# A change to a kernel

A Trainium2 kernel in Tile. Each change is traced through the code before it is run; then its result is given, and at the end why.

## The inputs

From the reference program:

~~~python
D_MODEL = 1024
BATCH = 1
SEQ = 2048
DEPTH = 1
D_MIX = D_MODEL
HEAD_DIM = 64
ATTN_WIDTH = D_MIX // 2
ATTN_HEADS = ATTN_WIDTH // HEAD_DIM
CONV_DIM = D_MIX - ATTN_WIDTH
CONV_GROUPS = 8
CONV_K = 3
D_FF = 2816
BLOCK_Q = 128
EPS = 1e-6
N_MOD = 6
IN_SPLITS = (ATTN_WIDTH, 2 * ATTN_WIDTH, 3 * ATTN_WIDTH, 3 * ATTN_WIDTH + ATTN_HEADS,
             3 * ATTN_WIDTH + ATTN_HEADS + CONV_DIM, 3 * ATTN_WIDTH + ATTN_HEADS + 2 * CONV_DIM)
D_IN = 3 * ATTN_WIDTH + ATTN_HEADS + 3 * CONV_DIM
kernel_name = "hymba_fox_shortconv_convffn_adaln"
_drawn_inputs = setup_inputs
def setup_inputs(seed: int = 0) -> dict:
    key = jax.random.key(seed)
    ks = jax.random.split(key, 16)
    f32 = jnp.float32
    nrm = lambda k, shape, std: jax.random.normal(k, shape, f32) * std
    return {
        "x": nrm(ks[0], (BATCH, SEQ, D_MODEL), 1.0),
        "c": nrm(ks[1], (BATCH, D_MODEL), 1.0),
        "w_ada": nrm(ks[2], (DEPTH, D_MODEL, N_MOD * D_MODEL), 0.5 * D_MODEL ** -0.5),
        "b_ada": nrm(ks[3], (DEPTH, N_MOD * D_MODEL), 0.02),
        "norm1_g": 1.0 + nrm(ks[4], (DEPTH, D_MODEL), 0.02),
        "w_in": nrm(ks[5], (DEPTH, D_MODEL, D_IN), D_MODEL ** -0.5),
        "b_forget": jax.random.uniform(ks[6], (DEPTH, ATTN_HEADS), f32, 1.0, 4.0),
        "q_norm_g": 1.0 + nrm(ks[7], (DEPTH, HEAD_DIM), 0.02),
        "k_norm_g": 1.0 + nrm(ks[8], (DEPTH, HEAD_DIM), 0.02),
        "conv_mix_w": nrm(ks[9], (DEPTH, CONV_K, CONV_DIM), CONV_K ** -0.5),
        "w_out": nrm(ks[10], (DEPTH, D_MIX, D_MODEL), D_MIX ** -0.5),
        "norm2_g": 1.0 + nrm(ks[11], (DEPTH, D_MODEL), 0.02),
        "w_up": nrm(ks[12], (DEPTH, D_MODEL, 2 * D_FF), D_MODEL ** -0.5),
        "ffn_conv_w": nrm(ks[13], (DEPTH, CONV_K, 2 * D_FF), CONV_K ** -0.5),
        "w_down": nrm(ks[14], (DEPTH, D_FF, D_MODEL), D_FF ** -0.5),
    }
def setup_inputs(seed=0):
    import zlib
    import numpy as np
    out = dict(_drawn_inputs(seed))
    spreads = {}
    factors = {'norm1_g': 6.038,
     'q_norm_g': 200.0,
     'k_norm_g': 200.0,
     'norm2_g': 63.172,
     'b_forget': 57.136}
    for name, (base, spread) in spreads.items():
        noise = np.random.default_rng([zlib.crc32(name.encode()), seed]).standard_normal(out[name].shape)
        drawn = base * np.exp(spread * noise) if base else spread * noise
        out[name] = __import__('jax').numpy.asarray(drawn.astype(out[name].dtype))
    for name, factor in factors.items():
        out[name] = (out[name] * factor).astype(out[name].dtype)
    return out
~~~

## The kernel

This version passes the check below. Parts that the changes do not touch are left out, as marked.

~~~python
from contextlib import ExitStack
from itertools import chain
import concourse.bass as bass
import concourse.tile as tile
from concourse import mybir
from concourse.masks import make_identity
from concourse._compat import with_exitstack
F32 = mybir.dt.float32
F32R = mybir.dt.float32r
F16 = mybir.dt.float16
BF16 = mybir.dt.bfloat16
I32 = mybir.dt.int32
AF = mybir.ActivationFunctionType
ALU = mybir.AluOpType
AX = mybir.AxisListType
PSUM = bass.MemoryType.PSUM
DRAM = bass.MemoryType.DRAM
P = 128
S = 2048
D = 1024
H = 8
DH = 64
AW = 512
CD = 512
DFF = 2816
NT = S // P
KD = D // P
# ... lines 28 to 32 left out
WU = (NT + 1) * P
WB = 9
# ... lines 35 to 38 left out
LINES = 528
NTEMP = 7
@with_exitstack
def kernel_body(
# ... lines 43 to 46 left out
    w_ada: bass.AP,
    b_ada: bass.AP,
    norm1_g: bass.AP,
    w_in: bass.AP,
    b_forget: bass.AP,
# ... lines 52 to 60 left out
):
    nc = tc.nc
    V, A, G, T = nc.vector, nc.scalar, nc.gpsimd, nc.tensor
    x, c, out = x[0], c[0:1], out[0]
    w_ada, b_ada, w_in, w_out, w_up, w_down = w_ada[0], b_ada[0:1], w_in[0], w_out[0], w_up[0], w_down[0]
    b_forget, ffn_conv_w, conv_mix_w = b_forget[0:1], ffn_conv_w[0], conv_mix_w[0]
    const = ctx.enter_context(tc.tile_pool(name="const", bufs=1))
    edge = ctx.enter_context(tc.tile_pool(name="edge", bufs=1, side="right"))
    edge.tile([P, 120], F32, name="edge")
    dram = ctx.enter_context(tc.tile_pool(name="dram", bufs=1, space=DRAM))
# ... lines 71 to 74 left out
    v_sc = dram.tile([S, AW], F32, name="v_sc")
    v16_sc = dram.tile([4, S, 2, P], F16, name="v16_sc")
    nf_sc = dram.tile([H, S], F32, name="nf_sc")
    m_at = [dram.tile([P, S], F32, name=f"m_at{i}") for i in range(4)]
    m_cv = [dram.tile([P, S], F32, name=f"m_cv{i}") for i in range(4)]
    x1_sc = [dram.tile([P, D], F32, name=f"x1_sc{i}") for i in range(NT)]
    y_op = {n: [dram.tile([P, D], F32, name=f"y_{n}_{j}") for j in range(NJ)] for n in ("b11", "b21", "b22", "t1", "t2", "t3", "t4")}
    w_sc = [dram.tile([P, 2 * D], F32, name=f"w_sc{j}") for j in range(NJ)]
    up_sc = [dram.tile([P, 7 * D], F16, name=f"up_sc{i}") for i in range(NPAIR)]
# ... lines 84 to 87 left out
    ones = const.tile([P, P], F32, name="ones")
    V.memset(ones, 1.0)
    maskb = const.tile([P, P], BF16, name="maskb")
    V.memset(maskb, 0.0)
    G.affine_select(out=maskb, in_=maskb, pattern=[[-1, P]], compare_op=ALU.is_ge, fill=NEG, base=0, channel_multiplier=1)
    cst = const.tile([P, P], F32, name="cst")
    g2n = const.tile([P, KD], F32, name="g2n")
    fcw = const.tile([P, 132], F32, name="fcw")
    a1 = const.tile([P, KD], F32, name="a1")
    sh1 = const.tile([P, KD], F32, name="sh1")
    a2 = const.tile([P, KD], F32, name="a2")
    sh2 = const.tile([P, KD], F32, name="sh2")
    cact = const.tile([P, KD], F32, name="cact")
# ... lines 101 to 103 left out
    gates = const.tile([P, 2 * D], F32, name="gates")
    halo = const.tile([P, 2 * NPAIR, 2], F32, name="halo")
    G.memset(halo, 0.0)
    bf_b = const.tile([P, H], F32, name="bf_b")
    fg = const.tile([P, H, NT], F32, name="fg")
    vmax = const.tile([P, NT], F32, name="vmax")
# ... lines 110 to 115 left out
        yield V.tensor_scalar(b, v.bitcast(I32), 1, None, op0=ALU.logical_shift_right)
# ... lines 117 to 122 left out
    def rsqrt(*args):
        for _ in rsqrt_steps(*args):
            pass
    def pool_copy(dst, src):
        G.tensor_scalar(dst, src, 1.0, 0.0, op0=ALU.mult, op1=ALU.add)
    K = tc.keep_in_program_order
    def mm3(acc, ah, al, bh, bl, first, last, pin=True):
        for a, b, st, sp in ((ah, bh, first, False), (ah, bl, False, False), (al, bh, False, last)):
            ins = T.matmul(acc, lhsT=a, rhs=b, start=st, stop=sp)
            if pin:
                K(ins)
    st = ExitStack()
    end = ctx.enter_context(ExitStack())
    with ExitStack() as ph:
        wpool = ph.enter_context(tc.tile_pool(name="wpool", bufs=8))
        ps_t = ph.enter_context(tc.tile_pool(name="ps_t", bufs=2, space=PSUM))
        ps_m = ph.enter_context(tc.tile_pool(name="ps_m", bufs=6, space=PSUM))
        h_hi = [[None] * 4 for _ in range(KD)]
        h_lo = [[None] * 4 for _ in range(KD)]
        def alloc_h(pool, chunks):
            for k in range(KD):
                for i in chunks:
                    t = pool.tile([P, 1024], F16, name=f"h{k}_{i}")
                    h_hi[k][i], h_lo[k][i] = t[:, 0:512], t[:, 512:1024]
        scales = wpool.tile([P, 8], F32, name="scales", bufs=1)
        rh = scales[:, 0:1]
        def power_of_two(pool, m, s, top):
            n = m.shape[1]
            pt = pool.tile([P, 512], F32, tag="tr", name="pt")
            K(T.transpose(pt[0:n, 0:P], m, ident))
            top = top[0:n, 0:n]
            K(V.tensor_reduce(top[:, 0:1], pt[0:n, 0:P], axis=AX.X, op=ALU.max))
            K(V.tensor_scalar(top, ident[0:n, 0:n], top[:, 0:1], None, op0=ALU.mult))
            yield
            pt = pool.tile([P, 512], F32, tag="tr", name="pt")
            K(T.matmul(pt[:, 0:n], lhsT=ones[0:n, :], rhs=top, start=True, stop=True))
# ... lines 159 to 163 left out
        def unscale(rw, both, inv):
            V.tensor_tensor(both, rw, rh, op=ALU.mult)
            V.reciprocal(inv, both)
        junk_w = wpool.tile([P, LINES], BF16, name="junk_w", bufs=1)
        def weigh(raw, n, at):
            A.activation(junk_w[:, 0:n], raw, AF.Abs, accum_out=at)
        def scaled_split(pair, raw, scale):
            hi, lo = pair
            A.activation(hi, raw, AF.Copy, scale=scale)
            V.scalar_tensor_tensor(lo, raw, scale, hi, op0=ALU.mult, op1=ALU.subtract)
        def weight_group(srcs, shape, tag, at_once=1):
            n = len(srcs)
            g = wpool.tile([P, 16], F32, tag="group", name="group", bufs=3)
            rw, both, inv, eps, m, top = g[:, 0:1], g[:, 1:2], g[:, 2:3], g[:, 3:4], g[:, 4:5], g[:, 5:6]
            sums = g[:, 8 : 8 + n]
            raws, pairs = [], []
            def steps():
                for src in srcs:
                    raws.append(wpool.tile([P, LINES], F32, tag="wr", name="wr")[:, 0:512])
                    nc.sync.dma_start(raws[-1].rearrange("p (k n) -> p k n", n=shape[-1]) if len(shape) == 3 else raws[-1], src)
                yield
                for i, raw in enumerate(raws):
                    weigh(raw, 512, sums[:, i : i + 1])
                    if i % 2:
                        yield
                V.tensor_reduce(m, sums, axis=AX.X, op=ALU.max)
                chain = power_of_two(ps_t, m, rw, top)
                next(chain)
                yield
                yield
                next(chain, None)
                unscale(rw, both, inv)
                V.scalar_tensor_tensor(eps, both, EPS, both, op0=ALU.mult, op1=ALU.mult)
                yield
                for n, raw in enumerate(raws, 1):
                    t = wpool.tile([P, 2 * LINES], F16, tag=tag, name=tag)
                    pair = t[:, 0:512], t[:, 512:1024]
                    scaled_split(pair, raw, rw)
                    pairs.append([p.rearrange("p (k n) -> p k n", n=shape[-1]) if len(shape) == 3 else p for p in pair])
# ... lines 203 to 206 left out
            return pairs, (inv, eps), steps()
        def columns_of(col, tag):
            return weight_group([w_in[k * P : (k + 1) * P, col : col + AW] for k in range(KD)], [P, AW], tag)
        def conv_group(j):
            return weight_group(
                [
                    w_in[hf * 512 : (hf + 1) * 512, col + j * P : col + (j + 1) * P].rearrange("(k p) n -> p k n", p=P)
                    for col in (3 * AW + H, 3 * AW + H + 2 * CD, 3 * AW + H + CD) for hf in range(2)
                ],
                [P, 4, P], ("wh", "wl")[j % 2], 2 if j else 1,
            )
        with ExitStack() as pa:
            ap = pa.enter_context(tc.tile_pool(name="ap", bufs=1, side="right"))
            wap = tc.tile_pool(name="wap", bufs=4)
            wap_pool = wap.__enter__()
            sm = ap.tile([P, P], F32, name="sm")
            sm2 = ap.tile([P, P], F32, name="sm2")
            sm3 = ap.tile([P, P], F32, name="sm3")
            V.memset(sm, 0.0)
            V.memset(sm3, 0.0)
            rows = lambda v: v.rearrange("a (r k) -> (a r) k", k=P)
            nc.sync.dma_start(sm[64:72, :], rows(c))
            nc.sync.dma_start(sm[0:48, :], rows(b_ada))
            nc.sync.dma_start(sm[48:56, :], rows(norm1_g))
            x_t = []
            hap = tc.tile_pool(name="ha", bufs=1, side="right")
            ha = hap.__enter__()
            hf0 = [ha.tile([P, 512], F32, name=f"hf{k}") for k in range(KD)]
            h0 = [[ha.tile([P, 512], F32R, name=f"h{e}{k}") for e in "hl"] for k in range(KD)]
            wsum = ap.tile([P, KD], F32, name="wsum")
            wv16 = []
            def load_x(ch):
                for i in range(4 * ch, 4 * ch + 4):
                    x_t.append(ap.tile([P, D], F32, tag="x", name="x_t", bufs=8))
                    nc.sync.dma_start(x_t[i], x[i * P : (i + 1) * P, :])
            load_x(0)
            pt = ps_t.tile([P, 512], F32, tag="tr", name="pt")
            T.transpose(pt[:, 0:P], sm, ident)
            V.tensor_copy(cst[:, 0:72], pt[:, 0:72])
            cc = cst[:, 64:72]
            ce = ap.tile([P, KD], F32, name="ce")
            A.activation(ce, cc, AF.Exp, scale=-1.0)
            V.tensor_scalar(ce, ce, 1.0, None, op0=ALU.add)
            V.reciprocal(ce, ce)
            V.tensor_tensor(cact, cc, ce, op=ALU.mult)
# ... lines 252 to 315 stand in the diff
                    pool_copy(h_hi[k][ch], hf32)
                    K(V.tensor_tensor(h_lo[k][ch], hf32, h_hi[k][ch], op=ALU.subtract))
                    return
                K(A.activation(h0[k][0], hf32, AF.Copy))
                return lambda: K(V.tensor_tensor(h0[k][1], hf32, h0[k][0].bitcast(F32), op=ALU.subtract))
            def value_products(pv, ch, t, k):
                ah, al = [h[:, t * P : (t + 1) * P] for h in ((h_hi[k][ch], h_lo[k][ch]) if ch else h0[k])]
                for n in range(2):
                    bh, bl = [w[:, n * 260 : (n + 1) * 260] for w in (wv16 if ch else wv)[k]]
                    mm3(pv[n][:, 0:260], ah, al, bh, bl, k == 0, k == KD - 1)
            hs = scales[:, 2:4]
            hm = scales[:, 4:6]
            htop = scales[:, 6:8]
            def first_scales():
                t, u = [ap.tile([P, KD], F32, tag=n, name="abs") for n in ("abs_a", "abs_s")]
                for src, dst in ((a1, t), (sh1, u)):
                    K(V.tensor_scalar(dst, src, -1.0, None, op0=ALU.mult))
                    K(V.tensor_tensor(dst, dst, src, op=ALU.max))
                K(V.scalar_tensor_tensor(t, t, 32.0, u, op0=ALU.mult, op1=ALU.add))
                K(V.tensor_reduce(hm[:, 0:1], t, axis=AX.X, op=ALU.max))
                K(V.tensor_reduce(hm[:, 1:2], wsum, axis=AX.X, op=ALU.max))
                yield
                chain = power_of_two(ps_t, hm, hs, htop)
                next(chain)
                yield
                next(chain, None)
                K(V.tensor_copy(rh, hs[:, 0:1]))
                K(V.tensor_scalar(a1, a1, rh, None, op0=ALU.mult))
                K(V.tensor_scalar(sh1, sh1, rh, None, op0=ALU.mult))
                yield
                for k in range(KD):
                    t = ap.tile([P, 2 * LINES], F16, tag="wv", name="wv16", bufs=8)
                    pair = t[:, 0 : AW + H], t[:, LINES : LINES + AW + H]
                    scaled_split(pair, rv[k], hs[:, 1:2])
                    wv16.append(pair)
                    if k == 3:
                        yield
                unscale(hs[:, 1:2], hm[:, 0:1], hm[:, 1:2])
                yield
            def pin(norms):
                for ins in norms:
# ... lines 357 to 388 stand in the diff
                for j in range(2):
                    nc.sync.dma_start(sm3[84 + i : 85 + i, j * DH : (j + 1) * DH], g)
            fr = rows(ffn_conv_w)
            nc.sync.dma_start(sm2, fr[0:P, :])
            nc.sync.dma_start(sm3[86:90, :], fr[P:132, :])
            for ch in range(4):
                if ch == 2:
                    load_x(3)
                    for g, col in ((0, 2 * D), (1, 5 * D)):
                        nc.sync.dma_start(gates[:, g * D : (g + 1) * D], b_ada[0, col : col + D].partition_broadcast(P))
                for t in range(4):
                    i = ch * 4 + t
                    if (ch, t) == (2, 1):
                        pin(normalize(3))
                    if i < 3:
                        pv = early[i]
                    else:
                        pv = [ps_m.tile([P, 512], F32, tag="mm", name="pv") for _ in range(2)]
                        for k in range(KD):
# ... lines 408 to 427 stand in the diff
                    if i == 5:
                        hap.__exit__(None, None, None)
                        alloc_h(ph.enter_context(tc.tile_pool(name="hc", bufs=1)), (2, 3))
                    if i == 4:
                        w_k, u_k, group = columns_of(AW, "wh")
                    if i >= 4:
                        next(group)
                    if i >= 12:
                        next(group)
            pt = ps_t.tile([P, 512], F32, tag="tr", name="pt")
            T.transpose(pt[:, 0:P], sm3, ident)
            T.transpose(pt[:, P : 2 * P], sm2, ident)
            V.tensor_copy(cst[:, 72:90], pt[:, 72:90])
            V.tensor_copy(g2n, pt[:, 56:64])
            V.tensor_copy(fcw[:, 0:P], pt[:, P : 2 * P])
            V.tensor_copy(fcw[:, P:132], pt[:, 86:90])
            V.tensor_scalar(gq[:, 0:1], cst[:, 84:85], 0.125, None, op0=ALU.mult)
            V.tensor_copy(gq[:, 1:2], cst[:, 85:86])
        bp = ph.enter_context(tc.tile_pool(name="bp", bufs=2))
        loads = tc.tile_pool(name="lp", bufs=1, side="right")
        lp = loads.__enter__()
        n = [P, P]
        f2 = fg.rearrange("p h t -> p (h t)")
        e_ = bp.tile(n, F32, tag="e_", name="e_", bufs=1)
        s_ = bp.tile(n, F32, tag="s_", name="s_", bufs=1)
        p_ = bp.tile(n, F32, tag="p_", name="p_", bufs=1)
        V.tensor_scalar(e_, f2, -1.0, None, op0=ALU.mult)
        V.tensor_tensor(e_, e_, f2, op=ALU.max)
        A.activation(e_, e_, AF.Exp, scale=-1.0)
        V.tensor_scalar(s_, e_, 2.0, None, op0=ALU.add)
        V.reciprocal(s_, s_)
        V.tensor_tensor(s_, s_, e_, op=ALU.mult)
        V.tensor_tensor(e_, s_, s_, op=ALU.mult)
        V.tensor_scalar(p_, e_, 1.0 / 17, None, op0=ALU.mult)
        for m in range(7, 0, -1):
            V.scalar_tensor_tensor(p_, p_, 1.0 / (2 * m + 1), e_, op0=ALU.add, op1=ALU.mult)
        V.scalar_tensor_tensor(p_, p_, 1.0, s_, op0=ALU.add, op1=ALU.mult)
        V.tensor_scalar(e_, f2, 0.0, None, op0=ALU.min)
        V.scalar_tensor_tensor(f2, p_, -2.0, e_, op0=ALU.mult, op1=ALU.add)
        tri = bp.tile(n, F32, tag="p_", name="tri", bufs=1)
        G.affine_select(out=tri, in_=ones, pattern=[[1, P]], compare_op=ALU.is_ge, fill=0.0, base=0, channel_multiplier=-1)
        blk = bp.tile([P, H, NT], F32, tag="s_", name="blk", bufs=1)
        G.affine_select(
            out=blk, in_=ones.rearrange("p (h t) -> p h t", h=H), pattern=[[-NT, H], [0, NT]],
            compare_op=ALU.is_ge, fill=0.0, base=0, channel_multiplier=1,
        )
        G.affine_select(
            out=blk, in_=blk, pattern=[[NT, H], [1, NT]], compare_op=ALU.is_gt, fill=0.0, base=0, channel_multiplier=-1,
        )
        G.affine_select(
            out=blk, in_=blk, pattern=[[NT, H], [0, NT]], compare_op=ALU.is_ge, fill=0.0, base=NT - 1,
# ... lines 479 to 481 left out
        def running_sum():
            pc = ps_t.tile([P, 512], F32, tag="tr", name="pc")
            K(T.matmul(pc[:, 0:P], lhsT=f2, rhs=tri, start=True, stop=True))
            V.tensor_copy(cum, pc[:, 0:P])
        def running_offset():
            po = ps_t.tile([P, 512], F32, tag="tr", name="po")
            K(T.matmul(po[:, 0:1], lhsT=blk.rearrange("p h t -> p (h t)"), rhs=cum[:, P - 1 : P], start=True, stop=True))
# ... lines 489 to 494 left out
        def largest_gains():
            pt = ps_t.tile([P, 512], F32, tag="tr", name="pt")
            K(T.transpose(pt[0:2, 0:P], gq, ident))
            V.tensor_reduce(gm[:, 0:1], pt[0:2, 0:P], axis=AX.X, op=ALU.max, apply_absolute_value=True)
            V.tensor_scalar(gm, ident[0:2, 0:2], gm[:, 0:1], 8.0, op0=ALU.mult, op1=ALU.mult)
        def gain_scales():
            pt = ps_t.tile([P, 512], F32, tag="tr", name="pt")
            K(T.matmul(pt[:, 0:2], lhsT=ones[0:2, :], rhs=gm, start=True, stop=True))
# ... lines 503 to 513 left out
        def largest_value():
            vm = bp.tile([P, 1], F32, name="vm", bufs=1)
            V.tensor_reduce(vm, vmax, axis=AX.X, op=ALU.max)
            pt = ps_t.tile([P, 512], F32, tag="tr", name="pt")
            K(T.transpose(pt[0:1, 0:P], vm, ident))
            V.tensor_reduce(vr, pt[0:1, 0:P], axis=AX.X, op=ALU.max)
        def value_scale():
            pt = ps_t.tile([P, 512], F32, tag="tr", name="pt")
            K(T.matmul(pt[:, 0:1], lhsT=ones[0:1, :], rhs=vr, start=True, stop=True))
# ... lines 523 to 528 left out
        def value_tile(i):
            vt = bp.tile([P, AW], F32, tag="tf", name="vt")
            nc.sync.dma_start(vt, v_sc[i * P : (i + 1) * P, :])
            def split():
                vo = bp.tile([P, H, P], F16, tag="th", name="vo")
                v3 = vt.rearrange("p (h d) -> p h d", d=DH)
                A.activation(vo[:, :, 0:DH], v3, AF.Copy, scale=vs)
                V.scalar_tensor_tensor(vo[:, :, DH:P], v3, vs, vo[:, :, 0:DH], op0=ALU.mult, op1=ALU.subtract)
# ... lines 537 to 542 left out
        def value_tiles(i):
            if splits:
                splits.pop()()
            if i < NT:
                splits.append(value_tile(i))
        def project(w, units, col, gain, dst_hi, dst_lo, hooks, lull, group):
            def finish(i, qn):
                pt = ps_t.tile([P, 512], F32, tag="tr", name="pt")
                for j in range(4):
                    K(T.transpose(
# ... lines 553 to 557 left out
                A.activation(tf, pt, AF.Copy, scale=gain)
                pool_copy(th, tf)
                V.tensor_tensor(tl, tf, th, op=ALU.subtract)
# ... lines 561 to 563 left out
            for i in range(NT):
                ch, t = divmod(i, 4)
                acc = ps_m.tile([P, 512], F32, tag="mm", name="acc")
                for k in range(KD):
                    ah, al = h_hi[k][ch][:, t * P : (t + 1) * P], h_lo[k][ch][:, t * P : (t + 1) * P]
                    mm3(acc, ah, al, w[k][0], w[k][1], k == 0, k == KD - 1)
                    if k == 3 and lull[0] <= i < lull[1]:
                        magnitudes()
                    if k == MID and len(normed) == 3:
                        finish(*normed.pop(0))
                next(group)
                a3 = acc.rearrange("p (h d) -> p h d", d=DH)
                sq = bp.tile([P, 512], F32, tag="z", name="sq")
                A.activation(sq, acc, AF.Square)
                r = bp.tile([P, 16], F32, tag="r", name="r")[:, 0:H]
                V.tensor_reduce(r, sq.rearrange("p (h d) -> p h d", d=DH), axis=AX.X, op=ALU.add)
                V.tensor_scalar(r, r, 1.0 / DH, units[1], op0=ALU.mult, op1=ALU.add)
                rsqrt(bp, r, H, "rq")
                qn = bp.tile([P, H, DH], F32, tag="qn", name="qn", bufs=4)
                V.tensor_tensor(qn, a3, r.unsqueeze(2).broadcast_to([P, H, DH]), op=ALU.mult)
                normed.append((i, qn))
# ... lines 585 to 590 left out
            def finish_last():
                finish(*normed.pop(0))
# ... lines 593 to 595 left out
        def load_ada(m):
            col, q = (3, 4, 2, 5)[m // 4] * D, m % 4
            wms = [lp.tile([P, 256], F32, tag="wm", name="wm", bufs=16) for _ in range(KD)]
            for k, wm in enumerate(wms):
                nc.sync.dma_start(wm, w_ada[k * P : (k + 1) * P, col + q * 256 : col + (q + 1) * 256])
            return col, q, wms
        def modulate(col, q, wms):
            acc = bp.tile([P, 256], F32, tag="mo", name="mo", bufs=2)
            for k, wm in enumerate(wms):
                if k == 0:
                    V.tensor_scalar(acc, wm, cact[:, 0:1], None, op0=ALU.mult)
                else:
                    V.scalar_tensor_tensor(acc, wm, cact[:, k : k + 1], acc, op0=ALU.mult, op1=ALU.add)
            def columns():
                pm = ps_t.tile([P, 512], F32, tag="tr", name="pm")
                for u in range(2):
                    K(T.matmul(
                        pm[:, u : u + 1], lhsT=acc[:, u * P : (u + 1) * P], rhs=ones[:, 0:1], start=True, stop=True
                    ))
                j = q * 2
                if col == 3 * D:
# ... lines 617 to 622 left out
            def rows():
                o = (0 if col == 2 * D else D) + q * 256
                pm = ps_t.tile([P, 512], F32, tag="tr", name="pm")
                K(T.matmul(pm[:, 0:256], lhsT=ones, rhs=acc, start=True, stop=True))
                V.tensor_tensor(gates[:, o : o + 256], pm[:, 0:256], gates[:, o : o + 256], op=ALU.add)
            return columns if col in (3 * D, 4 * D) else rows
        pieces, ahead = [], []
        def piece():
            if pieces:
                pieces.pop(0)()
            if ahead:
                pieces.append(modulate(*ahead.pop(0)))
            if taken[1] < 16:
                ahead.append(load_ada(taken[1]))
# ... lines 637 to 640 left out
        def magnitudes():
            while len(up_tiles) == 3 or seen[0] == 88 and up_tiles:
                n, t = up_tiles.pop(0)
                K(A.activation(t, t, AF.Abs, accum_out=l1[:, n : n + 1]))
            if seen[0] < 88:
# ... lines 646 to 649 left out
                up_tiles.append((n, t))
                seen[0] += 1
        def down_sums():
            todo = []
            def load(j):
                ab = [lp.tile([P, D], F32, tag="wd", name="wd", bufs=4) for _ in range(2)]
                for e, w in enumerate(ab):
                    K(nc.sync.dma_start(w, w_down[(2 * j + e) * P : (2 * j + e + 1) * P, :]))
                todo.append(ab)
            def keep(j, n, src0, src1, op):
                t = lp.tile([P, 512], F32, tag="ws", name="ws", bufs=6)
                K(V.tensor_tensor(t, src0, src1, op=op))
                kept.append(lambda: K(nc.sync.dma_start(w_sc[j][:, n * 512 : (n + 1) * 512], t)))
                return t
            ws = bp.tile([P, 2 * NJ], F32, name="wsum", bufs=1)
            junk = bp.tile([P, D], BF16, name="junk", bufs=1)
# ... lines 666 to 668 left out
            for j in range(NJ):
                if j + 1 < NJ:
                    load(j + 1)
                while kept:
                    kept.pop(0)()
                wide = todo.pop(0)
                (a11, a21), (a12, a22) = [[w[:, 0:512], w[:, 512:1024]] for w in wide]
                s1 = keep(j, 0, a21, a22, ALU.add)
                yield
                keep(j, 2, a11, a21, ALU.subtract)
                s2 = keep(j, 1, s1, a11, ALU.subtract)
                yield
                keep(j, 3, a12, s2, ALU.subtract)
                for e in range(2):
                    w = wide.pop(0)
                    K(A.activation(junk, w, AF.Abs, accum_out=ws[:, 2 * j + e : 2 * j + e + 1]))
                yield
            K(V.tensor_reduce(bf_b[:, 0:1], ws, axis=AX.X, op=ALU.max))
            while True:
                while kept:
                    kept.pop(0)()
                yield
        wsums = down_sums()
        def up_scales():
            m = bp.tile([P, 2], F32, name="m", bufs=1)
            t, u = [bp.tile([P, KD], F32, tag=n, name="abs", bufs=1) for n in ("p_", "s_")]
# ... lines 695 to 698 left out
            V.tensor_reduce(m[:, 0:1], t, axis=AX.X, op=ALU.max)
            V.tensor_reduce(m[:, 1:2], l1, axis=AX.X, op=ALU.max)
            yield
            pt = ps_t.tile([P, 512], F32, tag="tr", name="pt")
            K(T.transpose(pt[0:2, 0:P], m, ident))
            V.tensor_reduce(gm[:, 0:1], pt[0:2, 0:P], axis=AX.X, op=ALU.max)
            V.tensor_scalar(gm, ident[0:2, 0:2], gm[:, 0:1], None, op0=ALU.mult)
            yield
            pt = ps_t.tile([P, 512], F32, tag="tr", name="pt")
            K(T.matmul(pt[:, 0:2], lhsT=ones[0:2, :], rhs=gm, start=True, stop=True))
# ... lines 709 to 720 left out
        w_q, u_q, group = columns_of(0, "wl")
        last_k = project(w_k, u_k, AW, gq[:, 1:2], k_hi, k_lo, {0: largest_gains, 1: gain_scales, 3: running_sum, 4: running_offset, 7: largest_value, 9: value_scale}, (0, 13), group)
        convs = [conv_group(0)]
        last_q = project(w_q, u_q, 0, gq[:, 0:1], q_hi, q_lo, {0: last_k, 1: last_k, 2: last_k, 3: piece, 6: piece, 9: piece, 12: piece, 15: piece}, (2, 15), convs[0][2])
        def load_head(h):
            pr, r0 = h // 2, (h % 2) * DH
            r1 = r0 + DH
            tiles, steps = [], []
            load = lambda *a: steps.append(lambda: nc.sync.dma_start(*a))
            for tag, srcs in (("kh", (k_hi,)), ("qs", (q_hi, q_lo)), ("kl", (k_lo,))):
                t = sp.tile([P, S], F16, tag=tag, name=tag)
                for n, src in enumerate(srcs):
                    load(t[n * DH : (n + 1) * DH, :], src[r0:r1, pr, :])
                tiles.append(t)
            t = sp.tile([P, S], F32, tag="nf", name="nf")
            load(t, nf_sc[h].partition_broadcast(P))
            for k in (tiles[0], tiles[2]):
                steps.append(lambda k=k: K(G.tensor_scalar(k[DH:P, :], k[0:DH, :], 1.0, 0.0, op0=ALU.mult, op1=ALU.add)))
            return (*tiles, t), steps
        for j in range(4):
            w, (inv, _), _ = convs[j]
            w = {name: w[2 * n : 2 * n + 2] for n, name in enumerate("xcb")}
            if j < 3:
                convs.append(conv_group(j + 1))
            zp = None
            for ch in range(4):
                if j == 3 and ch == 2:
                    loads.__exit__(None, None, None)
                    sp = st.enter_context(tc.tile_pool(name="sp", bufs=2, side="right"))
                    head, steps = load_head(0)
                    for step in steps:
                        step()
                pr = {}
                for name in ("x", "c", "b"):
                    pr[name] = ps_m.tile([P, 512], F32, tag="mm", name="pr")
                    for k in range(KD):
                        wh, wl = w[name][k // 4]
                        mm3(pr[name], wh[:, k % 4, :], wl[:, k % 4, :], h_hi[k][ch], h_lo[k][ch], k == 0, k == KD - 1)
                        if (j, ch, k) == (0, 0, MID):
                            last_q()
                    if j < 3 or (ch, name) == (0, "x"):
                        magnitudes()
                    if j < 3:
                        next(convs[j + 1][2])
                    next(wsums)
                z = bp.tile([P, LINES], F32, tag="z", name="z")[:, 0:514]
                if ch == 0:
                    G.memset(z[:, 0:2], 0.0)
                else:
                    G.tensor_copy(z[:, 0:2], zp[:, 512:514])
                A.activation(z[:, 2:514], pr["x"], AF.Copy, scale=inv)
                V.scalar_tensor_tensor(z[:, 2:514], pr["c"], inv, z[:, 2:514], op0=ALU.mult, op1=ALU.mult)
                zp = z
                if j or ch:
                    piece()
                if (j, ch) == (3, 0):
                    scales = up_scales()
                elif j == 3:
                    next(scales)
                bt = bp.tile([P, 512], F32, tag="qn", name="bt", bufs=4)
                A.activation(bt, pr["b"], AF.Copy, scale=inv)
                y = bp.tile([P, 512], F32, tag="tf", name="y")
                cw = [cst[:, 72 + 4 * m + j : 73 + 4 * m + j] for m in range(3)]
                G.tensor_scalar(y, z[:, 0:512], cw[0], None, op0=ALU.mult)
# ... lines 785 to 787 left out
                V.tensor_reduce(vmax[:, 4 * j + ch : 4 * j + ch + 1], y, axis=AX.X, op=ALU.max, apply_absolute_value=True)
                nc.scalar.dma_start(m_cv[j][:, ch * 512 : (ch + 1) * 512], y)
# ... lines 790 to 792 left out
    def raw_tile():
        return fq.tile([P, 1024], F32, tag="raw", name="raw", bufs=4)
    def pair_tiles():
        return (
            fq.tile([P, 1024], F32R, tag="hi", name="hi", bufs=4),
            fq.tile([P, 1024], F32R, tag="lo", name="lo", bufs=4),
        )
    def halves(tiles):
        return [[t[:, n * 512 : (n + 1) * 512] for t in tiles] for n in range(2)]
    order = (4, 5, 6, 7, 0, 1, 2, 3)
    wo, kept, src, wps, mp = {}, {}, {}, {}, {}
    def load_out(n):
# ... lines 805 to 810 left out
        return (
            lambda: K(G.tensor_tensor(t, t, gates[:, n0 : n0 + 512], op=ALU.mult)),
            lambda: K(A.activation(wo["junk"][:, 0:512], t, AF.Abs, accum_out=sums[:, n : n + 1])),
        )
    def out_scales(pool):
        K(V.tensor_reduce(om[:, 0:1], vmax, axis=AX.X, op=ALU.max))
        K(V.scalar_tensor_tensor(om[:, 0:1], vi, 32768.0, om[:, 0:1], op0=ALU.mult, op1=ALU.max))
        K(V.tensor_reduce(om[:, 1:2], sums, axis=AX.X, op=ALU.max))
        yield
        gm = rim[0:2, 22:24]
        pt = pool.tile([P, 512], F32, tag="x", name="pt")
        K(T.transpose(pt[0:2, 0:P], om, ident))
        top = rim[0:2, 24:25]
        K(V.tensor_reduce(top, pt[0:2, 0:P], axis=AX.X, op=ALU.max))
        K(V.tensor_tensor(gm, ident[0:2, 0:2], top.broadcast_to([2, 2]), op=ALU.mult))
        yield
        pt = pool.tile([P, 512], F32, tag="x", name="pt")
        K(T.matmul(pt[:, 0:2], lhsT=ones[0:2, :], rhs=gm, start=True, stop=True))
# ... lines 829 to 831 left out
        K(V.tensor_scalar(b0, b1, 0x7F800000, None, op0=ALU.bitwise_and))
        K(V.reciprocal(s1, s0))
        K(V.tensor_scalar(b0, b1, 0x7F800000, None, op0=ALU.bitwise_and))
        K(V.tensor_scalar(osc, s0, 16384.0, None, op0=ALU.mult))
# ... lines 836 to 843 left out
    def scaled_pair(tile, raw, scale):
        hi, lo = tile[:, 0:512], tile[:, 512:1024]
        K(A.activation(hi, raw, AF.Copy, scale=scale))
        K(V.scalar_tensor_tensor(lo, raw, scale, hi, op0=ALU.mult, op1=ALU.subtract))
        return hi, lo
    def prepare(Q, hf, i):
        k = order[i]
        if Q == 0:
            if (hf, i // 2) not in wps:
                wps[hf, i // 2] = fq.tile([P, 2048], F16, tag=("hi", "lo")[hf], name="wp", bufs=4)
# ... lines 854 to 859 left out
    def mixed(pool):
        todo = [(Q, hf, i) for Q in range(4) for hf in range(2) for i in range(8)]
        early = pool.tile([P, 4096], F16, tag="at", name="early")
# ... lines 863 to 868 left out
        for n, (Q, hf, i) in enumerate(todo):
# ... lines 870 to 883 left out
            if i == 0:
                acc = [ps_d.tile([P, 512], F32, tag="d", name="acc") for _ in range(4)]
# ... lines 886 to 899 left out
    with ExitStack() as ph:
        cs = ph.enter_context(tc.tile_pool(name="cs", bufs=6))
        cp = ph.enter_context(tc.tile_pool(name="cp", bufs=2))
# ... lines 903 to 924 left out
        def product(g):
            if len(products) > g:
                return
            while len(products) < min(g + GROUP, len(chunks)):
                h, u, _, i, c0, cw, last = chunks[len(products)]
# ... lines 930 to 938 left out
        def scores(un):
# ... lines 940 to 945 left out
            while taken[0] < len(chunks) and chunks[taken[0]][:2] == (un["h"], un["u"]):
                _, _, p, i, c0, cw, last = chunks[taken[0]]
# ... lines 948 to 962 left out
        def weights(un):
# ... lines 964 to 970 left out
            un["wide"] = wide = cp.tile([P, 2, WU - WB * P], F16, tag="wide", name="wide", bufs=3)
        def turn(un):
# ... lines 973 to 976 left out
            wide = un["wide"]
# ... lines 978 to 989 left out
            def rest():
                tl, pt, th = late.pop(0)
                K(V.tensor_tensor(tl, pt, th, op=ALU.subtract))
# ... lines 993 to 1044 left out
                    tm = cp.tile([P, 1024], F32, tag="wide", name="tm", bufs=3)[:, 0:512]
# ... lines 1046 to 1053 left out
        for s in range(H * nu + 8):
            h, u = divmod(s, nu)
            run = []
            if h < H:
                if u == 0:
                    steps = []
# ... lines 1060 to 1081 left out
            if s == H * nu:
                st.close()
                fq = end.enter_context(tc.tile_pool(name="fq", bufs=2, side="right"))
                ps_d = end.enter_context(tc.tile_pool(name="ps_d", bufs=4, space=PSUM, side="right"))
# ... lines 1086 to 1102 left out
    with ExitStack() as ph:
        fp = ph.enter_context(tc.tile_pool(name="fp", bufs=1))
# ... lines 1105 to 1132 left out
        def operand_scales():
            rim = part["rim"]
            m, gm, top, sc, inv = rim[:, 24:26], rim[0:2, 28:30], rim[0:2, 32:33], rim[:, 36:38], rim[:, 40:41]
# ... lines 1136 to 1162 left out
        def norm2(Q):
            if Q == 0:
                part["rim"] = fp.tile([P, 96], F32, name="rim2")
            ss = fp.tile([P, 16], F32, tag="ss", name="ss", bufs=2)[:, 0:4]
# ... lines 1167 to 1179 left out
            for k in range(4):
                if Q % 2 == 0:
                    for n, name in enumerate(("b11", "b21")):
                        h = columns(Q, 4 * n + k)
                        hi, lo = pair(name, k)
# ... lines 1185 to 1225 left out
        def norm2_late(Q):
            ss = fp.tile([P, 16], F32, tag="ss", name="ss", bufs=2)[:, 0:4]
# ... lines 1228 to 1244 left out
            if Q % 2 == 0:
                for k in range(4):
                    for n, name in enumerate(("b11", "b21")):
# ... lines 1248 to 1252 left out
                        hi, lo = pair(name, k)
# ... lines 1254 to 1292 left out
            for k in range(4):
                first = turn(Q, k)
# ... lines 1295 to 1309 left out
        add = lambda o, a, b: K(V.tensor_tensor(o, a, b, op=ALU.add))
# ... lines 1311 to 1317 left out
            raws = [raw_tile() if i else fp.tile([P, 1024], F32, tag="first", name="raw", bufs=2) for _ in range(2)]
# ... lines 1319 to 1379 left out
        def split_pair(raw):
            hi, lo = pair_tiles()
# ... lines 1382 to 1385 left out
        def split_scaled(raw):
            hi, lo = [fq.tile([P, 2048], F16, tag=t, name=t, bufs=4)[:, 0:1024] for t in ("hi", "lo")]
# ... lines 1388 to 1396 left out
        def load_operands(hv, p, j):
            w, y = plan[p]
            raw = raw_tile()
# ... lines 1400 to 1429 left out
                t12 = fq.tile([P, 1024], F32, tag="lo", name="t12", bufs=4)
# ... lines 1431 to 1436 left out
            t34 = fq.tile([P, 1024], F32, tag="lo", name="t34", bufs=4)
# ... lines 1438 to 1445 left out
        def up(hv):
# ... lines 1447 to 1474 left out
                y = fq.tile([P, 1024], F32, tag="hi", name="y", bufs=4)
# ... lines 1476 to 1481 left out
            for i in range(NPAIR):
                o11, o12, os2, os4, os3, o22, os1 = ops
                flush()
                X, Y, Z = [
# ... lines 1486 to 1535 left out
        def down(hv, side):
# ... lines 1537 to 1552 left out
            inv = part["rim"][:, 40:41]
# ... lines 1554 to 1559 left out
            def rest():
                if not spare:
                    g = fp.tile([P, 1024], F32, tag="first", name="g", bufs=2)
                    spare.extend((g[:, 0:512], g[:, 512:1024]))
                return spare.pop(0)
# ... lines 1565 to 1597 left out
            for e, (p, j) in enumerate(todo):
# ... lines 1599 to 1619 left out
                if j == 0 and p in (0, 2, 3, 5):
                    acc = banks({0: "dddd", 2: "uuud", 3: "dddu", 5: "uudd"}[p])
                if j != NJ - 2:
                    for t in range(4):
                        c = slice(t * P, (t + 1) * P)
                        for jj in (j,) if j < NJ - 1 else (j - 1, j):
                            yh, yl, wh, wl = pairs[p, jj]
# ... lines 1627 to 1637 left out
        steps = {Q: (norm2 if Q < 2 else norm2_late)(Q) for Q in range(4)}
        weights = first_weights()
        early = chain(steps[0], (None for _ in range(1)), steps[1], weights)
        for n, _ in enumerate(mix, 8):
            if n >= 17 and n % 8 != 7:
                next(early, None)
        for _ in early:
# ... lines 1645 to 1650 left out
def kernel(**inputs):
# ... lines 1652 to 1658 left out
    for name in _INS:
        a = _np.ascontiguousarray(inputs[name])
        arrays[f"in_{name}_dram"] = a
        args.append(nc.dram_tensor(f"in_{name}_dram", a.shape, _mybir.dt.from_np(a.dtype), kind="ExternalInput").ap())
    for i, (shape, dtype) in enumerate(_OUTS):
        dt = _mybir.dt.from_np(_np.dtype(dtype))
        args.append(nc.dram_tensor(f"out_{i}_dram", shape, dt, kind="ExternalOutput").ap())
# ... lines 1666 to 1669 left out
~~~

## The check

Each version is built for the chip and then run in the instruction-level simulator with its race detector on. The run must end, and the outputs must be finite and agree with the reference within bounds. A version can fail by a data race, a semaphore race, a deadlock, NaN or inf, wrong values, a read of memory that it has not written, or a refusal by the build. The simulator fills memory that was never written with NaN and refuses most reads of bytes that still belong to an earlier tile. Tile gives a tile its slot at its first write; tiles of one tag take their slots in the order in which the code first writes them, while other ready work may be reordered; a deadlock over slots is found when the kernel is built. The race detector takes semaphore waits and drains, with what follows from them, as order. Queue order serves between TensorE's matmuls and transposes, except in the row-tile case below; on another engine it does not order a compute instruction's write after an earlier compute instruction's read, whatever the distance. It also counts as data races, when nothing orders them, two engines on one PSUM bank and 32-partition quadrant, reads included; two matmuls from different row tiles of one tiling mode into one bank and quadrant; and two Pool instructions in which different Q7 cores both read or both write the same 16 partitions, the cores being counted from each operand's start partition. A wait on an engine's compute instruction covers its earlier compute instructions. Most reads of SBUF or PSUM bytes last written under another tensor's name are refused, padding included.

## Change 1, to the kernel above

~~~diff
--- before.py
+++ after.py
@@ -252,64 +252,87 @@
             bg = ap.tile([P, KD], F32, name="bg")
             V.scalar_tensor_tensor(bg, cst[:, KD : 2 * KD], 1.0, cst[:, 48:56], op0=ALU.add, op1=ALU.mult)
             wv, rv = [], []
-            def modulation(j, other=()):
-                other = iter(other)
-                pmod = ps_t.tile([P, 512], F32, tag="tr", name="pmod")
-                wa = wap_pool.tile([P, KD, 2 * P], F32, tag="wa", name="wa")
-                for s in range(2):
-                    nc.sync.dma_start(
-                        wa[:, :, s * P : (s + 1) * P],
-                        w_ada[:, s * D + j * P : s * D + (j + 1) * P].rearrange("(k p) n -> p k n", p=P),
-                    )
-                raw = wpool.tile([P, LINES], F32, tag="wr", name="wvr")[:, 0 : AW + H]
-                rv.append(raw)
-                nc.sync.dma_start(raw, w_in[j * P : (j + 1) * P, 2 * AW : 3 * AW + H])
-                acc = [wap_pool.tile([P, 2 * P], F32, tag=f"mo{e}", name="acc", bufs=2) for e in range(2)]
+            groups = [(0,), (1, 2), (3, 4), (5, 6), (7,)]
+            wide = []
+            def load_group(js):
+                n = len(js) * P
+                tiles = [wap_pool.tile([P, KD * 2 * P], F32, tag="wa", name="wa").rearrange("p (k n) -> p k n", n=2 * n) for _ in js]
+                rows_of = KD // len(js)
+                for e, wa in enumerate(tiles):
+                    for s in range(2):
+                        c0 = s * D + js[0] * P
+                        nc.sync.dma_start(
+                            wa[:, :, s * n : (s + 1) * n],
+                            w_ada[e * rows_of * P : (e + 1) * rows_of * P, c0 : c0 + n].rearrange("(k p) n -> p k n", p=P),
+                        )
+                wide.append([wa[:, k, :] for wa in tiles for k in range(rows_of)])
+                for j in js:
+                    raw = wpool.tile([P, LINES], F32, tag="wr", name="wvr")[:, 0 : AW + H]
+                    rv.append(raw)
+                    nc.sync.dma_start(raw, w_in[j * P : (j + 1) * P, 2 * AW : 3 * AW + H])
+            def modulation(js, lows, done):
+                wa, n = wide.pop(0), len(js) * P
+                acc = [ap.tile([P, LINES], F32, tag="wv", name="acc", bufs=8)[:, 0 : 2 * n] for _ in range(2)]
                 for k in range(KD):
                     a = acc[k % 2]
                     if k < 2:
-                        K(V.tensor_scalar(a, wa[:, k, :], cact[:, k : k + 1], None, op0=ALU.mult))
+                        K(V.tensor_scalar(a, wa[k], cact[:, k : k + 1], None, op0=ALU.mult))
                     else:
-                        K(V.scalar_tensor_tensor(a, wa[:, k, :], cact[:, k : k + 1], a, op0=ALU.mult, op1=ALU.add))
-                    for _ in range(2):
-                        for ins in other:
-                            K(ins)
-                            break
-                for ins in other:
-                    K(ins)
-                for s in range(2):
-                    for e in range(2):
-                        K(T.matmul(
-                            pmod[:, s : s + 1], lhsT=acc[e][:, s * P : (s + 1) * P], rhs=ones[:, 0:1], start=e == 0, stop=e == 1
-                        ))
+                        K(V.scalar_tensor_tensor(a, wa[k], cact[:, k : k + 1], a, op0=ALU.mult, op1=ALU.add))
+                    if k in (4, 6) and lows:
+                        lows.pop(0)()
+                if done:
+                    first_products(done.pop(0))
+                pmod = ps_t.tile([P, 512], F32, tag="tr", name="pmod")
+                for m, j in enumerate(js):
+                    for s in range(2):
+                        for e in range(2):
+                            c0 = s * n + m * P
+                            K(T.matmul(
+                                pmod[:, 2 * m + s : 2 * m + s + 1], lhsT=acc[e][:, c0 : c0 + P], rhs=ones[:, 0:1],
+                                start=e == 0, stop=e == 1,
+                            ))
+                return pmod
+            def modulated(j, pmod):
                 K(A.activation(sh1[:, j : j + 1], pmod[:, 0:1], AF.Identity, bias=cst[:, j : j + 1]))
                 K(A.activation(
                     a1[:, j : j + 1], pmod[:, 1:2], AF.Identity,
                     bias=bg[:, j : j + 1], scale=cst[:, 48 + j : 49 + j],
                 ))
-                hi, lo = [wpool.tile([P, LINES], F32R, tag=t, name=t)[:, 0 : AW + H] for t in ("wh", "wl")]
-                A.activation(hi, raw, AF.Copy)
-                V.tensor_tensor(lo, raw, hi.bitcast(F32), op=ALU.subtract)
-                weigh(raw, AW + H, wsum[:, j : j + 1])
-                wv.append((hi, lo))
+            def value_weights(js):
+                for j in js:
+                    raw = rv[j]
+                    hi, lo = [wpool.tile([P, LINES], F32R, tag=t, name=t)[:, 0 : AW + H] for t in ("wh", "wl")]
+                    K(A.activation(hi, raw, AF.Copy))
+                    K(V.tensor_tensor(lo, raw, hi.bitcast(F32), op=ALU.subtract))
+                    wv.append((hi, lo))
+                for j in js:
+                    K(A.activation(junk_w[:, 0 : AW + H], rv[j], AF.Abs, accum_out=wsum[:, j : j + 1]))
             def normalize(ch):
                 ss = ap.tile([P, 16], F32, tag="ss", name="ss", bufs=2)[:, 0:4]
                 for t in range(4):
                     i = ch * 4 + t
                     junk = ap.tile([P, D], BF16, tag="junk", name="junk")
                     K(A.activation(junk, x_t[i], AF.Square, accum_out=ss[:, t : t + 1]))
+                    if ch == 1 and t == 1:
+                        yield
+                if ch == 1:
+                    yield
                 yield V.tensor_scalar(ss, ss, 1.0 / D, EPS, op0=ALU.mult, op1=ALU.add)
                 yield from rsqrt_steps(ap, ss, 4, "r")
                 for t in range(4):
                     i = ch * 4 + t
                     if ch < 1 and t % 2:
-                        G.tensor_scalar(x_t[i], x_t[i], ss[:, t : t + 1], 0.0, op0=ALU.mult, op1=ALU.add)
+                        K(A.activation(x_t[i], x_t[i], AF.Copy, scale=ss[:, t : t + 1]))
                     else:
                         K(V.tensor_scalar(x_t[i], x_t[i], ss[:, t : t + 1], None, op0=ALU.mult))
-            def transpose_in(ch, k):
+            def turned_in(ch, k):
                 pt = ps_t.tile([P, 512], F32, tag="tr", name="pt")
                 for t in range(4):
                     K(T.transpose(pt[:, t * P : (t + 1) * P], x_t[ch * 4 + t][:, k * P : (k + 1) * P], ident))
+                return pt
+            def transpose_in(ch, k, pt=None):
+                pt = pt or turned_in(ch, k)
                 hf32 = ap.tile([P, 512], F32, tag="hf", name="hf32", bufs=2) if ch else hf0[k]
                 K(A.activation(hf32, pt, AF.Identity, bias=sh1[:, k : k + 1], scale=a1[:, k : k + 1]))
                 if ch:
@@ -357,32 +380,53 @@
                     K(ins)
             early = [[ps_m.tile([P, 512], F32, tag="mm", name="pv") for _ in range(2)] for _ in range(3)]
             first = first_scales()
-            for k in range(KD + 2):
-                if k < KD:
-                    modulation(k, () if k else normalize(0))
-                if 0 < k <= KD:
-                    if k == KD:
+            def first_products(k, steps=()):
+                for t in range(3):
+                    value_products(early[t], 0, t, k)
+                    if t in steps:
                         next(first)
-                    rest()
-                if k < KD:
-                    rest = transpose_in(0, k)
-                if k == KD - 1:
-                    load_x(1)
-                    load_x(2)
-                    next(first)
-                if k == KD:
-                    norms = normalize(1)
+            norms = normalize(1)
+            for js in groups:
+                load_group(js)
+            load_x(1)
+            load_x(2)
+            pin(normalize(0))
+            lows, done = [], []
+            turned = turned_in(0, 0)
+            for js in groups:
+                pmod = modulation(js, lows, done)
+                if js == (7,):
+                    value_weights(js)
                     next(norms)
-                if k >= 2:
-                    for t in range(3):
-                        value_products(early[t], 0, t, k - 2)
-                        if k == KD and t == 1:
-                            next(first)
+                for m, j in enumerate(js):
+                    modulated(j, pmod[:, 2 * m : 2 * m + 2])
+                    lows.append(transpose_in(0, j, turned))
+                    if j == js[-1] and done:
+                        first_products(done.pop(0))
+                    if j + 1 < KD:
+                        turned = turned_in(0, j + 1)
+                if js != (7,):
+                    value_weights(js)
+                done += js
+            next(first)
+            next(first)
+            next(norms)
+            lows.pop(0)()
+            first_products(7, (0,))
             wap.__exit__(None, None, None)
             alloc_h(ph.enter_context(tc.tile_pool(name="hb", bufs=1)), (0, 1))
+            def read_values(i, pv):
+                vt = ap.tile([P, AW], F32, tag="vt", name="vt", bufs=2)
+                inv = hm[:, 1:2] if i >= 4 else 1.0
+                K(A.activation(vt[:, 0:260], pv[0][:, 0:260], AF.Copy, scale=inv))
+                K(A.activation(vt[:, 260:AW], pv[1][:, 0:252], AF.Copy, scale=inv))
+                K(V.scalar_tensor_tensor(fg[:, :, i], pv[1][:, 252:260], inv, bf_b, op0=ALU.mult, op1=ALU.add))
+                K(V.tensor_reduce(vmax[:, i : i + 1], vt, axis=AX.X, op=ALU.max, apply_absolute_value=True))
+                nc.scalar.dma_start(v_sc[i * P : (i + 1) * P, :], vt)
+            nc.sync.dma_start(bf_b, b_forget[0].partition_broadcast(P))
+            read_values(0, early[0])
+            pin(norms)
             next(first)
-            pin(norms)
-            nc.sync.dma_start(bf_b, b_forget[0].partition_broadcast(P))
             nc.sync.dma_start(sm3[56:64, :], rows(norm2_g))
             nc.sync.dma_start(sm3[72:84, :], rows(conv_mix_w))
             for i, g in enumerate((q_norm_g, k_norm_g)):
@@ -408,20 +452,15 @@
                             value_products(pv, ch, t, k)
                             if (i, k) == (3, 0):
                                 next(first)
-                            turned = {3: 1, 6: 2, 11: 3}
-                            if i in turned and k >= 4:
-                                transpose_in(turned[i], k - 4)
-                            elif i - 1 in turned and k < 4:
-                                transpose_in(turned[i - 1], k + 4)
+                            chunk_at = {3: 1, 6: 2, 11: 3}
+                            if i in chunk_at and k >= 4:
+                                transpose_in(chunk_at[i], k - 4)
+                            elif i - 1 in chunk_at and k < 4:
+                                transpose_in(chunk_at[i - 1], k + 4)
                             elif (i, k) == (4, 4):
                                 pin(normalize(2))
-                    vt = ap.tile([P, AW], F32, tag="vt", name="vt", bufs=2)
-                    inv = hm[:, 1:2] if ch else 1.0
-                    K(A.activation(vt[:, 0:260], pv[0][:, 0:260], AF.Copy, scale=inv))
-                    K(A.activation(vt[:, 260:AW], pv[1][:, 0:252], AF.Copy, scale=inv))
-                    K(V.scalar_tensor_tensor(fg[:, :, i], pv[1][:, 252:260], inv, bf_b, op0=ALU.mult, op1=ALU.add))
-                    K(V.tensor_reduce(vmax[:, i : i + 1], vt, axis=AX.X, op=ALU.max, apply_absolute_value=True))
-                    nc.scalar.dma_start(v_sc[i * P : (i + 1) * P, :], vt)
+                    if i:
+                        read_values(i, pv)
                     if i in (4, 5):
                         for k in range(4 * t, 4 * t + 4):
                             scaled_split((h_hi[k][0], h_lo[k][0]), hf0[k], rh)
~~~

### Trace

Step 1. The diff in order.
- `modulation(j, other)` becomes `load_group`, `modulation(js, lows, done)`, `modulated` and `value_weights`. It touches tags "wa" (wap, 4 slots), "wr" (8), "wv" (ap, 8, now shared with `acc`), "wh"/"wl" and "tr" (2 PSUM slots). Tags "mo0"/"mo1" go.
- `normalize` gains bare yields for chunk 1, and a Pool multiply becomes an ACT one.
- `transpose_in` splits off `turned_in`.
- The driving loop is rewritten over `groups`; all loads, including `load_x(1)` and `load_x(2)`, are traced before the first modulation.
- `read_values` is factored out, and tile 0 is read before the main loop. The dict `turned` becomes `chunk_at`.

Step 2. Shapes in `load_group`. For (0,), n=128, the tile has 2048 floats viewed with inner size 256, so k=8 and `rows_of`=8. For (1,2), n=256, inner 512, k=4, `rows_of`=4, and two tiles cover rows 0–511 and 512–1023. Each DMA is [P, k, n] on both sides. `wide` receives 8 entries of width 2n: 256 or 512. Columns `s * D + js[0] * P` give shift for s=0 and scale for s=1. `acc[:, 0 : 2 * n]` reaches at most 512 of 528, and the slice `s * n + m * P` ends at 512. In `modulated`, columns 2m and 2m+1 are shift and scale, as before. The arithmetic keeps the even/odd split over k.

Step 3. Accumulation in `pmod`: up to four columns share a bank, each opened with `start=e == 0`. Could a later start clear an open group? The Trainium skill's PSUM page says `first_mm` clears bits over the whole bank but leaves data. Here e is innermost and every matmul is pinned by `K`, so each two-matmul group closes before the next starts. The data of column 0 survives. Closed.

Step 4. "tr" slots, two of them. `turned_in(0, 0)` holds one and `pmod` of (0,) the other. `modulated(0)` reads `pmod`, then `transpose_in(0, 0, turned)` frees the first, and only then does `turned_in(0, 1)` write. In (1,2): `turned(1)` and `pmod` live; j=1 frees `turned(1)`, `turned(2)` follows; j=2 frees both, then `turned(3)`; then the next `pmod`. At j=7 no further turn is made, so `power_of_two` finds slots free. Never more than two are live. `pt = pt or turned_in(ch, k)` relies on a slice or tile being truthy; nothing printed makes it false.

Step 5. Is `lo` of k traced before the product that reads it?
- (0,): lows=[L0], done=[0].
- (1,2): at k=4 L0 is popped, then products 0; lows=[L1,L2], done=[1,2].
- (3,4): L1 at k=4, L2 at k=6, products 1, and at j=4 products 2; done=[3,4].
- (5,6): L3, L4, products 3, and at j=6 products 4; done=[5,6].
- (7,): L5, L6, products 5; `value_weights`; at j=7 products 6; done=[7].
- After: `lows.pop(0)()` is L7, then `first_products(7, (0,))`.

`wv[k]` is appended before each use, since `value_weights(js)` precedes the next group's products. The order of k is 0..7, so start and stop fall right.

Step 6. The generator `first`. Stage A reads `a1`, `sh1` and `wsum`: both `next(first)` calls stand after the loop, when all 8 columns are written. Stage C scales `a1` and `sh1`, and it comes inside `first_products(7, (0,))`, after `transpose_in(0, 7)`. Stage D is the `next(first)` after `pin(norms)`, and E is at `(i, k) == (3, 0)`. That is five stages and five calls, with chunk 1's transposes from i=3, k≥4, using the scaled values. `hs[:, 1:2]` is ready in C for D.

Step 7. `normalize(1)` bare yields: would `pin` call `K(None)`? The first `next(norms)` runs squares 0 and 1 and stops at the first bare yield; the second runs squares 2 and 3 and stops at the other. `pin(norms)` then resumes at `yield V.tensor_scalar`. For chunks 0, 2 and 3 the tests on `ch == 1` fail. No None reaches `K`. The body of `rsqrt_steps` is left out in part, but its use is unchanged.

Step 8. Loads ahead of slots. "wa" has eight tiles over four slots: tile 5 (group 2) needs tile 1, read by modulation (0,); tile 8 needs tile 4, read by group (3,4). `load_x(2)` writes x tiles 8–11 with 8 slots, traced before `normalize(0)` and `turned_in(0, k)` read tiles 0–3. Does this deadlock? The slot is given at the first write and a release depends on all accessors, later-traced ones included. These DMAs are not pinned, and their traced order is wa and raws group by group, then x(1), x(2). Readers of tiles 0–3 need `load_x(0)`, the `sm` loads, the wa tiles and raws, all of which are traced ahead of x(2). Group (7,)'s wa waits only on group (3,4), whose loads lie earlier. What stands behind x(2), such as `bf_b`, is needed only after the chunk 0 transposes. No cycle.

Step 9. "wv": ten `acc` tiles over 8 slots, each pair released by its group's matmuls; then eight `wv16`, whose last four need the final accs, already consumed. Both kinds are 2112 bytes. "wr": exactly eight raws, held until D and E; `columns_of` first loads at i=4, after E. "wh"/"wl": eight each. "mm": six for `early`; i=3 takes the pair that `read_values(0, early[0])` frees.

Step 10. Pinned ACT order: could `A.activation(hi, raw, AF.Copy)` block something its own raw waits for? raw 3 and raw 4 are traced behind wa tile 5, which waits only on V and on modulation (0,). V ahead of that is `normalize(0)`. No back edge appears. In (7,), `value_weights` and two squares precede `modulated(7)` on ACT; the squares need `load_x(1)`, traced behind the wa tiles and raws. Fine.

Step 11. New operands. `A.activation(x_t[i], x_t[i], AF.Copy, scale=ss[...])` takes a [P,1] pointer scale, which the skill's ScalarE page allows. It removes a Pool instruction and adds none.

Step 12. `read_values(0, early[0])`: the DMA into `bf_b` is traced just before it; `inv` is 1.0 for i<4, as `ch` gave. `if i:` prevents a second read of tile 0. `hm[:, 1:2]` for i≥4 is written by E at i=3. `vt` and `fg` keep their indices.

Step 13. Space: wa stays 4 × 8 KiB, 4 KiB of "mo" goes, and "wv" keeps its width. `hb` needs 8 × 2 × 2 KiB = 32 KiB in the place that wap leaves. No growth.

Step 14. Weighing. No fault was found. The riskiest access is x tiles 8–11 being traced ahead of the reads of 0–3; it is closed by the slot being given at first write, with the release waiting for the transposes in `turned_in`. A slot deadlock is the leading residual risk, then a slip in the truth test of `pt`. The forecast is that the version passes.

Verdict before the run: it passes the check (chance of passing: 82 in 100).

### Result

The version passed the check.

## Why change 1 passed

A near version read memory that it had not written, or went out of bounds:

~~~text
RuntimeError: Attempt to read data for sbuf tensor bf_b_231 (id: 21) accessed memory that's uninitialized
~~~

From that version to this one:

~~~diff
--- before.py
+++ after.py
@@ -271,5 +271,5 @@
                     rv.append(raw)
                     nc.sync.dma_start(raw, w_in[j * P : (j + 1) * P, 2 * AW : 3 * AW + H])
-            def modulation(js, lows):
+            def modulation(js, lows, done):
                 wa, n = wide.pop(0), len(js) * P
                 acc = [ap.tile([P, LINES], F32, tag="wv", name="acc", bufs=8)[:, 0 : 2 * n] for _ in range(2)]
@@ -282,4 +282,6 @@
                     if k in (4, 6) and lows:
                         lows.pop(0)()
+                if done:
+                    first_products(done.pop(0))
                 pmod = ps_t.tile([P, 512], F32, tag="tr", name="pmod")
                 for m, j in enumerate(js):
@@ -393,5 +395,5 @@
             turned = turned_in(0, 0)
             for js in groups:
-                pmod = modulation(js, lows)
+                pmod = modulation(js, lows, done)
                 if js == (7,):
                     value_weights(js)
@@ -400,8 +402,8 @@
                     modulated(j, pmod[:, 2 * m : 2 * m + 2])
                     lows.append(transpose_in(0, j, turned))
+                    if j == js[-1] and done:
+                        first_products(done.pop(0))
                     if j + 1 < KD:
                         turned = turned_in(0, j + 1)
-                    if done:
-                        first_products(done.pop(0))
                 if js != (7,):
                     value_weights(js)
@@ -422,8 +424,8 @@
                 K(V.tensor_reduce(vmax[:, i : i + 1], vt, axis=AX.X, op=ALU.max, apply_absolute_value=True))
                 nc.scalar.dma_start(v_sc[i * P : (i + 1) * P, :], vt)
+            nc.sync.dma_start(bf_b, b_forget[0].partition_broadcast(P))
             read_values(0, early[0])
             pin(norms)
             next(first)
-            nc.sync.dma_start(bf_b, b_forget[0].partition_broadcast(P))
             nc.sync.dma_start(sm3[56:64, :], rows(norm2_g))
             nc.sync.dma_start(sm3[72:84, :], rows(conv_mix_w))
~~~

`read_values` reads `bf_b` in `K(V.scalar_tensor_tensor(fg[:, :, i], pv[1][:, 252:260], inv, bf_b, op0=ALU.mult, op1=ALU.add))`. Its only printed writer in the `pa` block is `nc.sync.dma_start(bf_b, b_forget[0].partition_broadcast(P))`. Change 1 moves the read of tile 0 out of the main loop, to `read_values(0, early[0])`. In the `pa` block, the kernel before the change read `bf_b` only inside the loop, after that DMA had been traced.

The near version called `read_values(0, early[0])` first and traced the DMA after `next(first)`. Its message names `bf_b_231` as uninitialized memory, which fits that order. The deciding rule is that Tile derives a read-after-write wait from an access already traced, so a write traced later cannot feed an earlier read. The passing version places the DMA directly above the call.

The near diff also moves the product calls; nothing in the message points to them.

The early loads hold as well. In `load_x(2)`, tiles 8 to 11 take the slots of tiles 0 to 3, whose last readers are the chunk 0 transposes. The loads those transposes depend on are all traced ahead of `load_x(2)`, so no cycle closes.

On a chip. No chip run of this version is shown, and a pass in the simulator leaves that open.

The trace in hindsight. The forecast was right. Step 12 decided the place that broke nearby: it says the DMA into `bf_b` "is traced just before it". The closing step nevertheless ranked the x tiles as the riskiest access and not this one.

Recounted: five calls of `next(first)` meet five stages, eight "wa" tiles use four slots, ten `acc` tiles use eight slots of 2112 bytes, and `hb` takes 32 KiB.

Step 7 leaned on the partly left-out `rsqrt_steps`. Step 4 guessed that the tile in `pt or turned_in(ch, k)` is truthy. The pass does not settle that guess, since a falsy tile would only make `transpose_in` repeat the same transposes into a new tile. The pass does settle step 14's residual doubt about a slot deadlock.

To carry over. When a block that reads a constant tile is moved ahead of a loop, check that the DMA filling that tile is traced before the moved call, since Tile orders a read only after writes already traced.
